# A change to a kernel

A Trainium2 kernel in Tile for eight cores. Each change is traced through the code before it is run; then its result is given, and at the end why.

## The inputs

From the reference program:

~~~python
D_MODEL = 1024
BATCH = 1
SEQ = 512
DEPTH = 2
N_A = DEPTH // 2
N_B = DEPTH - N_A
DIFF_HEADS = 8
DIFF_HEAD_DIM = 64
DIFF_V_DIM = 2 * DIFF_HEAD_DIM
DIFF_QK_WIDTH = DIFF_HEADS * 2 * DIFF_HEAD_DIM
DIFF_V_WIDTH = DIFF_HEADS * DIFF_V_DIM
MLA_HEADS = 8
MLA_NOPE = 128
MLA_ROPE = 64
MLA_V = 128
Q_LORA = 384
KV_LORA = 256
D_FF = 4 * D_MODEL
ROPE_THETA = 10000.0
EPS = 1e-6
SUBLN_EPS = 1e-5
Q_BLOCK = 128
kernel_name = "yoco_diffattn_mla_hybrid"
_drawn_inputs = setup_float32
def setup_float32(seed: int = 0) -> dict:
    key = jax.random.key(0)
    ks = jax.random.split(key, 24)
    return {
        "x": jax.random.normal(ks[0], (BATCH, SEQ, D_MODEL), jnp.float32),
        "attn_norm_g": _g(ks[1], (DEPTH, D_MODEL)),
        "w_qkv_a": _w(ks[2], (N_A, D_MODEL, 2 * DIFF_QK_WIDTH + DIFF_V_WIDTH), D_MODEL),
        "lambda_q1": 0.1 * jax.random.normal(ks[3], (N_A, DIFF_HEAD_DIM), jnp.float32),
        "lambda_k1": 0.1 * jax.random.normal(ks[4], (N_A, DIFF_HEAD_DIM), jnp.float32),
        "lambda_q2": 0.1 * jax.random.normal(ks[5], (N_A, DIFF_HEAD_DIM), jnp.float32),
        "lambda_k2": 0.1 * jax.random.normal(ks[6], (N_A, DIFF_HEAD_DIM), jnp.float32),
        "subln_g": _g(ks[7], (N_A, DIFF_V_DIM)),
        "w_o_a": _w(ks[8], (N_A, DIFF_V_WIDTH, D_MODEL), DIFF_V_WIDTH),
        "kv_in_norm_g": _g(ks[9], (D_MODEL,)),
        "w_dkv": _w(ks[10], (D_MODEL, KV_LORA + MLA_ROPE), D_MODEL),
        "kv_norm_g": _g(ks[11], (KV_LORA,)),
        "w_ukv": _w(ks[12], (KV_LORA, MLA_HEADS * (MLA_NOPE + MLA_V)), KV_LORA),
        "w_dq": _w(ks[13], (N_B, D_MODEL, Q_LORA), D_MODEL),
        "q_norm_g": _g(ks[14], (N_B, Q_LORA)),
        "w_uq": _w(ks[15], (N_B, Q_LORA, MLA_HEADS * (MLA_NOPE + MLA_ROPE)), Q_LORA),
        "w_o_b": _w(ks[16], (N_B, MLA_HEADS * MLA_V, D_MODEL), MLA_HEADS * MLA_V),
        "mlp_norm_g": _g(ks[17], (DEPTH, D_MODEL)),
        "w_up": _w(ks[18], (DEPTH, D_MODEL, D_FF), D_MODEL),
        "w_down": _w(ks[19], (DEPTH, D_FF, D_MODEL), D_FF),
        "final_norm_g": _g(ks[20], (D_MODEL,)),
    }
def setup_float32(seed=0):
    import zlib
    import numpy as np
    out = dict(_drawn_inputs(seed))
    spreads = {}
    factors = {'lambda_q1': 2.863,
     'lambda_q2': 8.0,
     'subln_g': 3.788,
     'kv_in_norm_g': 8.0,
     'kv_norm_g': 8.0,
     'q_norm_g': 8.0,
     'mlp_norm_g': 2.678,
     'final_norm_g': 2.941}
    for name, (base, spread) in spreads.items():
        noise = np.random.default_rng([zlib.crc32(name.encode()), seed]).standard_normal(out[name].shape)
        drawn = base * np.exp(spread * noise) if base else spread * noise
        out[name] = __import__('jax').numpy.asarray(drawn.astype(out[name].dtype))
    for name, factor in factors.items():
        out[name] = (out[name] * factor).astype(out[name].dtype)
    return out
def setup_inputs():
    return {k: jnp.asarray(v).astype(jnp.bfloat16) for k, v in setup_float32(0).items()}
~~~

## The kernel

This version passes the check below.

~~~python
import math
import numpy as np
import ml_dtypes
import concourse.bass as bass
from concourse.masks import make_identity
from concourse import mybir
F16 = mybir.dt.float16
F32 = mybir.dt.float32
BF = mybir.dt.bfloat16
AF = mybir.ActivationFunctionType
OP = mybir.AluOpType
AX = mybir.AxisListType
CORES = ("core_a", "core_b", "hbm")
GROUPS = [list(range(8))]
def input_shard_spec():
    return {
        "x": (None, CORES, None),
        "w_up": (None, None, CORES),
        "w_down": (None, CORES, None),
        "w_ukv": (None, CORES),
        "w_uq": (None, None, CORES),
    }
def _tables():
    pos = np.arange(512, dtype=np.float32)
    inv = (np.float32(10000.0) ** (-np.arange(0, 64, 2, dtype=np.float32) / np.float32(64))).astype(np.float32)
    ang = pos[None, :] * inv[:, None]
    c1, s1 = np.cos(ang), np.sin(ang)
    cs = np.concatenate([c1, c1, s1, s1], axis=0)
    eye = np.eye(128, dtype=np.float32)
    perm = np.zeros((128, 128), np.float32)
    for d in range(128):
        if d % 64 < 32:
            perm[d + 32, d] = -1.0
        else:
            perm[d - 32, d] = 1.0
    dup = np.tile(np.eye(64, dtype=np.float32), (2, 2))
    f16 = np.concatenate([eye, perm, 16.0 * eye, dup, cs], axis=1).astype(np.float16)
    rep4 = np.tile(np.eye(32, dtype=np.float32), (1, 4))
    sm = np.concatenate([c1, s1, rep4], axis=1).astype(np.float16)
    mask = np.where(np.arange(128)[None, :] > np.arange(128)[:, None], -1e30, 0.0).astype(np.float32)
    one = np.ones((128, 128), np.float32)
    bf = np.concatenate([mask, one / 128.0], axis=1).astype(ml_dtypes.bfloat16)
    return f16, bf, sm
def kernel(tc, ins, outs):
    nc = tc.nc
    V, A, T, G, SY = nc.vector, nc.scalar, nc.tensor, nc.gpsimd, nc.sync
    f16_np, bf_np, sm_np = _tables()
    f16_d = nc.inline_tensor(f16_np, name="tab_f16")
    sm_d = nc.inline_tensor(sm_np, name="tab_sm")
    bf_d = nc.inline_tensor(bf_np, name="tab_bf16")
    ET = mybir.EngineType
    EPS = 1e-6
    lam_init = 0.8 - 0.6 * math.exp(0.0)
    with tc.sbuf_pool(name="w", bufs=1) as W, tc.sbuf_pool(name="s", bufs=2) as S, \
            tc.psum_pool(name="pb", bufs=7) as PB, \
            tc.psum_pool(name="pm", bufs=1) as PM, \
            tc.manual_schedule(engines={ET.PE, ET.Activation, ET.DVE, ET.SP, ET.Pool}):
        def bank(name, dt=F32, shape=(128, 512)):
            return PB.tile(list(shape), dt, name=name, tag="bk")
        def small(name, shape=(128, 512), dt=F32):
            return PM.tile(list(shape), dt, name=name, tag="sm")
        def after(dma, comp):
            tc.add_manual_dep(dma.ins if hasattr(dma, "ins") else dma, comp.ins.name if hasattr(comp, "ins") else comp.name,
                              mybir.DependencyInfo(mybir.DependencyClass.Sync, mybir.DependencyReason.DATA),
                              reason="keep bulk loads away from the exchanges")
        xo = W.tile([64, 1024], BF, name="xo")
        pid = SY.partition_id()
        A.dma_start(xo[:], ins["x"][0])
        gA = W.tile([16, 128], BF, name="gA")
        A.dma_start(gA[:], ins["attn_norm_g"][:, :].rearrange("l (k p) -> (l k) p", p=128))
        smt = W.tile([32, 1152], F16, name="smt")
        A.dma_start(smt[:], sm_d[:, :])
        lq = W.tile([128, 4, 64], BF, name="lq")
        eyeb_t = W.tile([128, 128], BF, name="eyeb_t")
        make_identity(nc, eyeb_t[:])
        wq = W.tile([128, 8, 3, 128], BF, name="wq")
        def load_wq(j):
            return SY.dma_start(wq[:, :, j, :],
                                ins["w_qkv_a"][0, :, bass.ds(pid * 128 + 1024 * j, 128)]
                                .rearrange("(k p) c -> p k c", p=128))
        tf = W.tile([128, 1024], F16, name="tf")
        tbf = W.tile([128, 256], BF, name="tbf")
        load_wq(0)
        load_wq(1)
        gB = W.tile([38, 128], BF, name="gB")
        rows = {}
        r0 = 0
        wo = [W.tile([128, 8, 1024], BF, name="wo0", tag="wo"), None]
        wup = [W.tile([128, 8, 512], BF, name=f"wup{l}") for l in range(2)]
        wdn = [W.tile([128, 4, 1024], BF, name=f"wdn{l}") for l in range(2)]
        wdkv = W.tile([128, 8, 384], BF, name="wdkv")
        wdq = W.tile([128, 8, 384], BF, name="wdq")
        wukv = W.tile([128, 2, 256], BF, name="wukv")
        wuq = W.tile([128, 3, 256], BF, name="wuq")
        cso = W.tile([128, 64], F16, name="cso")
        def load_wo(l, key, h, n=4):
            v = ins[key].rearrange("l (h p) d -> p (l h) d", p=128)
            return SY.dma_start(wo[l][:, n * h:n * h + n, :], v[:, n * h:n * h + n, :])
        def load_up(l, h):
            v = ins["w_up"][l].rearrange("(k p) c -> p k c", p=128)
            return SY.dma_start(wup[l][:, 4 * h:4 * h + 4, :], v[:, 4 * h:4 * h + 4, :])
        def load_dn(l, h):
            v = ins["w_down"][l].rearrange("(k p) c -> p k c", p=128)
            return SY.dma_start(wdn[l][:, 2 * h:2 * h + 2, :], v[:, 2 * h:2 * h + 2, :])
        def load_rest(mm):
            after(load_wq(2), mm)
            SY.dma_start(tf[:, 0:256], f16_d[:, 0:256])
            SY.dma_start(tbf[:], bf_d[:, :])
            for hh in range(4):
                load_wo(0, "w_o_a", hh, 2)
            SY.dma_start(tf[:, 256:1024], f16_d[:, 256:1024])
            SY.dma_start(cso[:], f16_d[:, bass.ds(pid * 64 + 512, 64)])
            for h in range(2):
                load_up(0, h)
        eye16f, perm = tf[:, 0:128], tf[:, 128:256]
        eyex16, dup, cs = tf[:, 256:384], tf[:, 384:512], tf[:, 512:1024]
        maskb, one128b = tbf[:, 0:128], tbf[:, 128:256]
        eyeb = eyeb_t[:]
        zer = W.tile([128, 512], BF, name="zer")
        V.memset(zer[:], 0.0)
        A.preload_act_table_set("natural_log_exp_and_others")
        epst = W.tile([128, 3], F32, name="epst")
        V.memset(epst[:, 0:1], EPS)
        V.memset(epst[:, 1:2], 1e-5)
        V.memset(epst[:, 2:3], math.log(1000.0))
        oneb_t = W.tile([128, 128], BF, name="oneb_t")
        V.memset(oneb_t[:], 1.0)
        oneb = oneb_t[:]
        one16 = W.tile([1, 1], F16, name="one16")
        V.memset(one16[:], 1.0)
        def warm(n, cols=512):
            dm = bank("dm")
            for _ in range(n):
                T.matmul(dm[:, 0:cols], zer[:, 0:128], zer[:, 0:cols], start=True, stop=True)
        def rsqrt(out, in_, e, bias=0.0):
            n = in_.shape[-1]
            ln = S.tile([128, 256], F32, name="ln")
            A.activation(ln[:, 0:n], in_, AF.Ln, bias=epst[:, e:e + 1])
            A.activation(out, ln[:, 0:n], AF.Exp, scale=-0.5, bias=bias)
        warm(5)
        g_ps = small("g_ps", (128, 16), BF)
        T.transpose(g_ps[:], gA[:], eyeb[0:16, 0:16])
        gTA = W.tile([128, 16], F32, name="gTA")
        V.tensor_copy(gTA[:], g_ps[:])
        PIECES = [(0, 2), (4, 6), (2, 4), (6, 8)]
        XP = [(0, 2), (2, 5), (5, 8)]
        xR = [W.tile([128, hi - lo, 512], F16, name=f"xR{lo}") for lo, hi in XP]
        rx = W.tile([128, 8, 64], F16, name="rx")
        YP = [(0, 2), (2, 4), (4, 6), (6, 7), (7, 8)]
        oR = [W.tile([128, 8, 64], F16, name=f"oR{l}") for l in range(2)]
        hR = [[W.tile([128, 8, (hi - lo) * 64], F16, name=f"hR{l}{lo}") for lo, hi in PIECES] for l in range(2)]
        rR = [W.tile([128, 8, 64], F32, name=f"rR{l}") for l in range(2)]
        yR = [[W.tile([128, 8, (hi - lo) * 64], F16, name=f"yR{l}{lo}") for lo, hi in YP] for l in range(2)]
        cRk = W.tile([128, 2, 512], F16, name="cRk")
        cRq = W.tile([128, 3, 512], F16, name="cRq")
        rC = W.tile([128, 3, 512], F16, name="rC")
        fR = [W.tile([128, 8, 256], BF, name=f"fR{h}") for h in range(2)]
        shared = [t[:] for t in oR + rR + fR + [cRk, cRq, rC, rx] + xR] + [t[:] for l in hR + yR for t in l]
        with tc.collective(replica_groups=GROUPS, shared_outs=shared, sems=34) as cc:
            sems = iter(cc.sems)
            def bcast(dst, src, **pat):
                s = next(sems)
                inc = cc.remote_dma_broadcast_einops(dst[:], src, remote_sem=s, **pat)
                cc.wait_inc(s, inc, acquire=[dst[:]])
            def stats(sq, st):
                for k in range(8):
                    T.matmul(st, oneb, sq[:, k * 64:(k + 1) * 64], start=(k == 0), stop=(k == 7))
            xop = [bank("xop", BF, (128, 4, 64)) for _ in range(2)]
            xgo = W.tile([128, 8, 64], F16, name="xgo", tag="hn")
            xoT = W.tile([128, 512], BF, name="xoT")
            sqx = W.tile([128, 512], BF, name="sqx", tag="sqm")
            for k in range(8):
                T.transpose(xop[k // 4][:, k % 4, :], xo[:, k * 128:(k + 1) * 128], eyeb[0:64, 0:64])
            warm(2)
            for b in range(2):
                V.tensor_tensor(xgo[:, 4 * b:4 * b + 4, :], xop[b][:],
                                gTA[:, 4 * b:4 * b + 4].unsqueeze(2).to_broadcast([128, 4, 64]), OP.mult)
                A.activation(sqx[:, b * 256:(b + 1) * 256], xop[b][:].rearrange("p k t -> p (k t)"), AF.Square,
                             scale=1.0 / 32.0)
                V.tensor_copy(xoT[:, b * 256:(b + 1) * 256], xop[b][:].rearrange("p k t -> p (k t)"))
            stx = small("stx")
            for k in range(8):
                T.matmul(stx[:, 0:64], oneb, sqx[:, k * 64:(k + 1) * 64], start=(k == 0), stop=(k == 7))
                if k == 3:
                    warm(2)
            rxo = W.tile([128, 64], F16, name="rxo")
            rsqrt(rxo[:], stx[:, 0:64], 0)
            csp = [bank("csp") for _ in range(2)]
            for i in range(2):
                T.matmul(csp[i][:], smt[:, 1024:1152], smt[:, i * 512:(i + 1) * 512], start=True, stop=True)
            for pi, (lo, hi) in enumerate(XP):
                if pi == 2:
                    bcast(rx, rxo[:], repeat="R p f -> S p R f")
                bcast(xR[pi], xgo[:, lo:hi, :], repeat="R p j t -> S p j (R t)")
            warm(1)
            for i, nme in enumerate(["lambda_q1", "lambda_k1", "lambda_q2", "lambda_k2"]):
                G.dma_start(lq[:, i, :], ins[nme][0:1, :].to_broadcast([128, 64]))
            for key, ap, n in (("mlp", ins["mlp_norm_g"][:, :].rearrange("l (k p) -> (l k) p", p=128), 16),
                               ("kvin", ins["kv_in_norm_g"][:].rearrange("(k p) -> k p", p=128), 8),
                               ("fin", ins["final_norm_g"][:].rearrange("(k p) -> k p", p=128), 8),
                               ("kvn", ins["kv_norm_g"][:].rearrange("(k p) -> k p", p=128), 2),
                               ("qn", ins["q_norm_g"][:, :].rearrange("l (k p) -> (l k) p", p=128), 3),
                               ("sub", ins["subln_g"][:, :], 1)):
                G.dma_start(gB[r0:r0 + n, :], ap)
                rows[key] = (r0, n)
                r0 += n
            xk = [xR[pi][:, k - lo, :] for pi, (lo, hi) in enumerate(XP) for k in range(lo, hi)]
            rxv = rx[:].rearrange("p r t -> p (r t)")
            cosr = W.tile([128, 512], F16, name="cosr")
            sinr = W.tile([128, 512], F16, name="sinr")
            z = [bank(f"z{j}") for j in range(2)]
            rs0 = W.tile([128, 4], F32, name="rs0")
            for lo, hi in XP:
                for j in (1, 0):
                    for k in range(lo, hi):
                        mm = T.matmul(z[j][:], wq[:, k, j, :], xk[k], start=(k == 0), stop=(k == 7))
                        if k == 0 and j == 1:
                            load_rest(mm)
                if lo == 2:
                    rsp = small("rsp", (128, 4))
                    for b in range(4):
                        T.matmul(rsp[:, b:b + 1], rxv[0:1, b * 128:(b + 1) * 128], one16[:], start=True, stop=True)
            V.tensor_tensor(cosr[:], csp[0][:], rxv, OP.mult)
            V.tensor_tensor(sinr[:], csp[1][:], rxv, OP.mult)
            V.tensor_copy(rs0[:], rsp[:])
            gTB = W.tile([128, 38], F32, name="gTB")
            def gain(key, lo=0, n=None):
                s, cnt = rows[key]
                n = cnt if n is None else n
                return gTB[:, s + lo:s + lo + n]
            gsub = W.tile([128, 1], F32, name="gsub")
            lp = W.tile([128, 2, 64], F32, name="lp")
            ls = W.tile([128, 2], F32, name="ls")
            le = W.tile([128, 2], F32, name="le")
            nlam = W.tile([128, 1], F32, name="nlam")
            qr = W.tile([128, 512], F16, name="qr", tag="qr")
            kr = W.tile([128, 512], F16, name="kr", tag="kr")
            zt = {}
            for j in (1, 0):
                za = S.tile([128, 512], F16, name="za")
                zb = S.tile([128, 512], F16, name="zb")
                if j == 1:
                    zz = z[j][:]
                else:
                    zc = W.tile([128, 512], F16, name="zc", tag="sqm")
                    A.activation(zc[:], z[j][:], AF.Copy)
                    zz = zc[:]
                V.tensor_tensor(za[:], zz, cosr[:], OP.mult)
                V.tensor_tensor(zb[:], zz, sinr[:], OP.mult)
                zt[j] = (za, zb)
            v_sb = W.tile([128, 4, 128], F16, name="v_sb", tag="v")
            vp = bank("vp", F32, (128, 4, 128))
            def rope_out(j, dst, sc):
                zo = bank("zo")
                T.matmul(zo[:], eye16f, zt[j][0][:], start=True, stop=False)
                T.matmul(zo[:], perm, zt[j][1][:], start=False, stop=True)
                A.activation(dst[:], zo[:], AF.Copy, scale=sc)
            def vblock(b):
                for k in range(8):
                    T.matmul(vp[:, b, :], xk[k][:, b * 128:(b + 1) * 128], wq[:, k, 2, :],
                             start=(k == 0), stop=(k == 7))
            def vout(b, eng):
                if eng is A:
                    A.activation(v_sb[:, b, :], vp[:, b, :], AF.Copy, scale=rs0[:, b:b + 1])
                else:
                    V.tensor_scalar(v_sb[:, b, :], vp[:, b, :], rs0[:, b:b + 1], None, OP.mult)
            vblock(0)
            vout(0, A)
            rope_out(1, kr, 1.0)
            rope_out(0, qr, 0.125)
            vblock(1)
            vout(1, A)
            G.tensor_tensor(lp[:], lq[:, 0:4:2, :], lq[:, 1:4:2, :], OP.mult)
            p_t = {i: (i + 1) * 128 for i in range(4)}
            class Attn:
                def __init__(self, ncomp, sp, ap, scores, v, ob, tag, qs=None):
                    self.qs = qs
                    self.n, self.sp, self.ap, self.scores, self.v, self.ob = ncomp, sp, ap, scores, v, ob
                    self.l = W.tile([128, 4, 2], F32, name="l" + tag)
                    self.nm = W.tile([128, 4, 2], F32, name="nm" + tag)
                    self.r = W.tile([128, 4, 2], F32, name="r" + tag)
                    self.p = [W.tile([128, 2, p_t[i]], F16, name=f"p{i}{tag}", tag=f"p{i}") for i in range(4)]
                    self.dg = [W.tile([128, 2, 128], F16, name=f"dgs{i}{tag}", tag=f"dgs{i}") for i in range(4)]
                    self.at = [W.tile([128, p_t[i]], F16, name=f"at{i}{tag}", tag=f"at{i}") for i in range(4)]
                def S(self, i):
                    def mask(c):
                        T.matmul(self.sp[i][c][:, p_t[i] - 128:p_t[i]], eyeb, maskb, start=False, stop=True,
                                 skip_group_check=True)
                    for c in range(self.n):
                        self.scores(c, self.sp[i][c], i, p_t[i])
                        if i == 0:
                            mask(c)
                    for c in range(self.n):
                        if i:
                            mask(c)
                def mx(self, i):
                    for c in range(self.n):
                        V.tensor_reduce(self.nm[:, i, c:c + 1], self.sp[i][c], AX.X, OP.max, negate=True)
                    if self.qs is not None:
                        V.tensor_tensor(self.nm[:, i, 0:1], self.nm[:, i, 0:1], self.qs[:, i:i + 1], OP.mult)
                def ex(self, i):
                    for c in range(self.n):
                        A.activation(self.p[i][:, c, :], self.sp[i][c], AF.Exp, bias=self.nm[:, i, c:c + 1],
                                     scale=1.0 if self.qs is None else self.qs[:, i:i + 1],
                                     accum_out=self.l[:, i, c:c + 1])
                def rec(self, i):
                    n = self.n
                    V.reciprocal(self.r[:, i, 0:n], self.l[:, i, 0:n])
                    self.dgs(i)
                def recs(self, blocks, eng=None):
                    lo, hi = min(blocks), max(blocks) + 1
                    st = hi - 1 - lo if len(blocks) > 1 else 1
                    V.reciprocal(self.r[:, lo:hi:st, 0:self.n], self.l[:, lo:hi:st, 0:self.n])
                    for i in blocks:
                        self.dgs(i, eng)
                def dgs(self, i, eng=None):
                    n = self.n
                    V.tensor_scalar(self.dg[i][:, 0, :], eye16f, self.r[:, i, 0:1], None, OP.mult)
                    if n == 2:
                        (eng or G).tensor_scalar(self.dg[i][:, 1, :], eye16f, self.r[:, i, 1:2], nlam[:], OP.mult, OP.mult)
                def tr(self, i):
                    self.ap[i] = bank("ap")[:, 0:p_t[i]]
                    for kb in range(i + 1):
                        for c in range(self.n):
                            T.matmul(self.ap[i][:, kb * 128:(kb + 1) * 128], self.p[i][:, c, kb * 128:(kb + 1) * 128],
                                     self.dg[i][:, c, :], start=(c == 0), stop=(c == self.n - 1))
                def ev(self, i, eng):
                    if eng is A:
                        A.activation(self.at[i][:], self.ap[i], AF.Copy)
                    else:
                        V.tensor_copy(self.at[i][:], self.ap[i])
                def pv(self, i):
                    ob = self.ob[i // 2][:, (i % 2) * 128:(i % 2 + 1) * 128]
                    for kb in range(i + 1):
                        T.matmul(ob, self.v[:, kb, :],
                                 self.at[i][:, kb * 128:(kb + 1) * 128], start=(kb == 0), stop=(kb == i))
            onT = W.tile([128, 512], F16, name="onT", tag="onT")
            def s_diff(c, sp, i, n):
                T.matmul(sp, qr[c * 64:(c + 1) * 64, i * 128:(i + 1) * 128], kr[c * 64:(c + 1) * 64, 0:n],
                         start=True, stop=False, skip_group_check=True)
            sp = {3: [bank("sp3")[:] for _ in range(2)], 2: [bank("sp2")[:, 0:384] for _ in range(2)]}
            t10 = [bank("sp10") for _ in range(2)]
            sp[1] = [t[:, 0:256] for t in t10]
            sp[0] = [t[:, 256:384] for t in t10]
            a1 = Attn(2, sp, {}, s_diff, v_sb, None, "d")
            for i in (1, 3, 2, 0):
                a1.S(i)
            vblock(2)
            vblock(3)
            warm(5)
            a1.mx(1)
            a1.ex(1)
            a1.mx(3)
            a1.ex(3)
            V.tensor_reduce(ls[:], lp[:], AX.X, OP.add)
            A.activation(le[:], ls[:], AF.Exp)
            G.tensor_tensor(nlam[:], le[:, 1:2], le[:, 0:1], OP.subtract)
            G.tensor_scalar(nlam[:], nlam[:], lam_init, None, OP.subtract)
            a1.mx(2)
            a1.ex(2)
            a1.mx(0)
            a1.ex(0)
            a1.recs((1, 3))
            a1.tr(1)
            a1.tr(3)
            vout(2, V)
            vout(3, V)
            a1.ev(3, A)
            a1.recs((2,))
            a1.tr(2)
            a1.ev(1, V)
            a1.ev(2, A)
            a1.recs((0,), V)
            a1.tr(0)
            a1.ev(0, V)
            a1.ob = {1: bank("ob1"), 0: bank("ob0")}
            a1.pv(3)
            a1.pv(1)
            a1.pv(2)
            a1.pv(0)
            gB_ps = small("gB_ps", (128, 38), BF)
            T.transpose(gB_ps[:], gB[:], eyeb[0:38, 0:38])
            osq = W.tile([128, 512], BF, name="osq")
            orr = W.tile([128, 512], F32, name="orr")
            def subln_a(h, eng):
                sl = slice(h * 256, (h + 1) * 256)
                if eng is A:
                    A.activation(osq[:, sl], a1.ob[h][:, 0:256], AF.Square)
                else:
                    V.tensor_tensor(osq[:, sl], a1.ob[h][:, 0:256], a1.ob[h][:, 0:256], OP.mult)
            def subln_b(h):
                sl = slice(h * 256, (h + 1) * 256)
                ost = bank("ost")
                T.matmul(ost[:, 0:256], one128b, osq[:, sl], start=True, stop=True)
                lnt = S.tile([128, 256], F32, name="ln")
                A.activation(lnt[:], ost[:, 0:256], AF.Ln, bias=epst[:, 1:2])
                return lambda: A.activation(orr[:, sl], lnt[:], AF.Exp, scale=-0.5)
            def subln_c(h):
                sl = slice(h * 256, (h + 1) * 256)
                V.scalar_tensor_tensor(onT[:, sl], a1.ob[h][:, 0:256], gsub[:], orr[:, sl], OP.mult, OP.mult)
            subln_a(1, A)
            subln_a(0, A)
            V.tensor_copy(gTB[:], gB_ps[:])
            V.tensor_scalar(gsub[:], gain("sub"), 1.0 - lam_init, None, OP.mult)
            fin1 = subln_b(1)
            fin0 = subln_b(0)
            fin1()
            fin0()
            subln_c(1)
            subln_c(0)
            bcast(oR[0], onT[:], rearrange="R p (S t) -> S p R t")
            h = [bank(f"h{i}") for i in range(2)]
            for i in range(2):
                T.matmul(h[i][:, 0:256], eyeb, xoT[:, i * 256:(i + 1) * 256], start=True, stop=False,
                         skip_group_check=True)
            hv = [t[:, 0:256].rearrange("p (k t) -> p k t", k=4) for t in h]
            warm(8)
            def layer(l, gate, mid, post):
                sq = W.tile([128, 512], BF, name=f"sqm{l}", tag="sqm")
                hn = W.tile([128, 512], F16, name=f"hn{l}", tag="hn")
                for pi, (lo, hi) in enumerate(PIECES):
                    b = lo // 4
                    sl = slice((lo % 4) * 64, (lo % 4) * 64 + 128)
                    for cb in range(lo, hi):
                        for hh in range(8):
                            T.matmul(h[b][:, (cb % 4) * 64:(cb % 4 + 1) * 64],
                                     wo[l][:, hh, cb * 128:(cb + 1) * 128],
                                     oR[l][:, hh, :], start=False, stop=(hh == 7), skip_group_check=True)
                    V.tensor_tensor(hn[:, lo * 64:hi * 64].rearrange("p (k t) -> p k t", k=2),
                                    hv[b][:, lo % 4:lo % 4 + 2, :],
                                    gain("mlp", 8 * l + lo, 2).unsqueeze(2).to_broadcast([128, 2, 64]), OP.mult)
                    bcast(hR[l][pi], hn[:, lo * 64:hi * 64], repeat="R p f -> S p R f")
                for b in range(2):
                    A.activation(sq[:, b * 256:(b + 1) * 256], h[b][:, 0:256], AF.Square, scale=1.0 / 32.0)
                warm(1)
                ups = [bank("up") for _ in range(4)]
                def up_mm(f, pi, gated):
                    lo, hi = PIECES[pi]
                    for k in range(lo, hi):
                        mm = T.matmul(ups[f][:].rearrange("p (r t) -> p r t", r=8),
                                      wup[l][:, k, f * 128:(f + 1) * 128],
                                      hR[l][pi][:, :, (k - lo) * 64:(k - lo + 1) * 64],
                                      start=(k == 0), stop=(pi == 3 and k == hi - 1))
                        if gated and k == lo:
                            gate(pi, mm)
                for f in range(4):
                    up_mm(f, 0, f == 0)
                st = small("st")
                stats(sq, st[:, 0:64])
                rp = W.tile([128, 64], F32, name=f"rp{l}", tag="rp")
                rsqrt(rp[:], st[:, 0:64], 0)
                bcast(rR[l], rp[:], repeat="R p f -> S p R f")
                for f in range(4):
                    up_mm(f, 1, f == 0)
                for f in range(4):
                    up_mm(f, 2, f == 0)
                    up_mm(f, 3, False)
                act = [W.tile([128, 512], F16, name=f"act{l}{f}", tag=f"act{f}") for f in range(4)]
                rv = rR[l][:].rearrange("p r t -> p (r t)")
                for f in range(4):
                    t = S.tile([128, 512], F16, name="relu")
                    V.scalar_tensor_tensor(t[:], ups[f][:], 0.0, rv, OP.max, OP.mult)
                    A.activation(act[f][:], t[:], AF.Square, scale=0.25)
                def y_out(q, lo, c0, n, src, eng):
                    dst = y_t[q][:, :, c0, :] if n == 8 else y_t[q][:, lo:lo + n, c0, :]
                    if eng is A:
                        A.activation(dst, src.rearrange("p (s t) -> p s t", s=n), AF.Copy)
                    else:
                        V.tensor_copy(dst, src.rearrange("p (s t) -> p s t", s=n))
                mid(0)
                y_t = []
                for q, (lo, hi) in enumerate(YP):
                    n = hi - lo
                    y_t.append(W.tile([128, 8, n, 64], F16, name=f"y{l}{q}", tag=f"y{q}"))
                    yp = [bank("yp") for _ in range(2)]
                    def dn(c, f, cs, out):
                        T.matmul(out, wdn[l][:, f, (lo + c) * 128:(lo + c + 1) * 128], act[f][:, cs],
                                 start=(f == 0), stop=(f == 3), skip_group_check=True)
                    if n == 2:
                        order = [(c, f) for c in range(2) for f in range(3)] + [(0, 3), (1, 3)] if q == 0 else \
                            [(c, f) for c in range(2) for f in range(4)]
                        for c, f in order:
                            dn(c, f, slice(0, 512), yp[c][:])
                        y_out(q, 0, 0, 8, yp[0][:], A)
                        y_out(q, 0, 1, 8, yp[1][:], V)
                    else:
                        for c in range(2):
                            for f in range(4):
                                dn(0, f, slice(c * 256, (c + 1) * 256), yp[c][:, 0:256])
                        y_out(q, 0, 0, 4, yp[0][:, 0:256], V)
                        y_out(q, 4, 0, 4, yp[1][:, 0:256], A)
                    bcast(yR[l][q], y_t[q][:].rearrange("p s c t -> p s (c t)"), rearrange="R p S f -> S p R f")
                    mid(q + 1)
                pe = []
                for q, (lo, hi) in enumerate(YP):
                    n = (hi - lo) * 64
                    c0 = (lo % 4) * 64
                    for R in range(8):
                        T.matmul(h[lo // 4][:, c0:c0 + n], eyex16, yR[l][q][:, R, :], start=False,
                                 stop=(R == 7), skip_group_check=True)
                    if hi % 4 == 0:
                        pe.append(post(hi // 4 - 1))
                for fn in pe:
                    fn()
            def gate0(pi, mm):
                if pi < 2:
                    after(load_dn(0, pi), mm)
                if pi == 0:
                    return
                if pi == 1:
                    SY.dma_start(wdkv[:, :, 0:320], ins["w_dkv"].rearrange("(k p) c -> p k c", p=128))
                    return
                wo[1] = W.tile([128, 8, 1024], BF, name="wo1")
                d = [SY.dma_start(wdq[:], ins["w_dq"][0].rearrange("(k p) c -> p k c", p=128)),
                     SY.dma_start(wukv[:], ins["w_ukv"].rearrange("(k p) c -> p k c", p=128)),
                     SY.dma_start(wuq[:, :, 0:192], ins["w_uq"][0].rearrange("(k p) c -> p k c", p=128)),
                     load_wo(1, "w_o_b", 0)]
                after(d[0], mm)
            wukvg, wuqg = wukv[:].bitcast(F16), wuq[:].bitcast(F16)
            def rotate0(step):
                if step == 0:
                    G.tensor_scalar(wdkv[:, :, 320:352], wdkv[:, :, 288:320], -1.0, None, OP.mult)
                    G.tensor_copy(wdkv[:, :, 352:384], wdkv[:, :, 256:288])
                if step == 2:
                    G.tensor_scalar(wuq[:, :, 192:224], wuq[:, :, 160:192], -1.0, None, OP.mult)
                    G.tensor_copy(wuq[:, :, 224:256], wuq[:, :, 128:160])
                if step == 3:
                    for k in range(2):
                        V.tensor_scalar(wukvg[:, k, :], wukv[:, k, :], gain("kvn", k, 1), None, OP.mult)
                    for k in range(3):
                        V.tensor_scalar(wuqg[:, k, :], wuq[:, k, :], gain("qn", k, 1), None, OP.mult)
            hk = W.tile([128, 8, 64], F16, name="hk")
            hq = W.tile([128, 8, 64], F16, name="hq")
            sq2 = W.tile([128, 512], BF, name="sq2", tag="sqm")
            cpt = []
            JK = [(0, wdkv, 0), (1, wdkv, 128), (2, wdkv, 256)]
            JQ = [(0, wdq, 0), (1, wdq, 128), (2, wdq, 256)]
            def cp_mm(t, js, src, ks):
                for k in ks:
                    for j, wt, lo in js:
                        T.matmul(t[:, j, :], wt[:, k, lo:lo + 128], src[:, k, :], start=(k == 0 and j == 0),
                                 stop=(k == 7), skip_group_check=True)
            def post0(b):
                sl = slice(4 * b, 4 * b + 4)
                V.tensor_tensor(hk[:, sl, :], hv[b],
                                gain("kvin", 4 * b, 4).unsqueeze(2).to_broadcast([128, 4, 64]), OP.mult)
                if b == 1:
                    A.activation(sq2[:, 256:512], h[1][:, 0:256], AF.Square, scale=1.0 / 32.0)
                V.tensor_tensor(hq[:, sl, :], hv[b],
                                gTA[:, 8 + 4 * b:12 + 4 * b].unsqueeze(2).to_broadcast([128, 4, 64]), OP.mult)
                if b == 0:
                    A.activation(sq2[:, 0:256], h[0][:, 0:256], AF.Square, scale=1.0 / 32.0)
                def pe():
                    if b == 0:
                        cpt.append(bank("cpk", F32, (128, 3, 64)))
                        cp_mm(cpt[0], JK, hk, range(0, 4))
                    else:
                        cp_mm(cpt[0], JK, hk, range(4, 8))
                return pe
            layer(0, gate0, rotate0, post0)
            ck = cpt[0]
            cqa, cqb = bank("cqa", F32, (128, 2, 64)), bank("cqb", F32, (128, 1, 64))
            cp_mm(cqa, JQ[:2], hq, range(0, 4))
            JB = [(0, wdq, 256)]
            cp_mm(cqb, JB, hq, range(0, 4))
            st0, stc = bank("st0"), bank("stc")
            kps = small("kps")
            rp2 = W.tile([128, 64], F32, name="rp2", tag="rp")
            csq = W.tile([128, 5, 64], BF, name="csq")
            kk = W.tile([128, 64], F16, name="kk")
            cnk = W.tile([128, 2, 64], F16, name="cnk")
            cnq = W.tile([128, 3, 64], F16, name="cnq")
            crx = W.tile([128, 3, 64], F16, name="crx")
            A.activation(cnk[:], ck[:, 0:2, :], AF.Copy)
            bcast(cRk, cnk[:], repeat="R p j t -> S p j (R t)")
            cp_mm(cqa, JQ[:2], hq, range(4, 8))
            cp_mm(cqb, JB, hq, range(4, 8))
            A.activation(csq[:, 0:2, :], ck[:, 0:2, :], AF.Square, scale=1000.0 / 16.0)
            V.tensor_tensor(kk[:], ck[:, 2, :], cso[:], OP.mult)
            V.tensor_copy(cnq[:, 0:2, :], cqa[:])
            A.activation(csq[:, 4, :], cqb[:, 0, :], AF.Square, scale=1000.0 * 384.0 ** -0.5)
            V.tensor_copy(cnq[:, 2, :], cqb[:, 0, :])
            bcast(cRq, cnq[:], repeat="R p j t -> S p j (R t)")
            A.activation(csq[:, 2:4, :], cqa[:], AF.Square, scale=1000.0 * 384.0 ** -0.5)
            stats(sq2, st0[:, 0:64])
            T.matmul(kps[:, 0:64], dup, kk[:], start=True, stop=True)
            for g, lo, n in ((0, 0, 2), (1, 2, 3)):
                for k in range(8):
                    T.matmul(stc[:, g * 64:(g + 1) * 64], oneb, sq2[:, k * 64:(k + 1) * 64], start=(g == 0 and k == 0),
                             stop=False, skip_group_check=True)
                for j in range(lo + n - 1, lo - 1, -1):
                    T.matmul(stc[:, g * 64:(g + 1) * 64], oneb, csq[:, j, :], start=False, stop=(j == lo),
                             skip_group_check=True)
            rsqrt(rp2[:], st0[:, 0:64], 0)
            V.tensor_tensor(crx[:, 2, :], kps[:, 0:64], rp2[:], OP.mult)
            rsqrt(crx[:, 0:2, :].rearrange("p g t -> p (g t)"), stc[:, 0:128], 0, epst[:, 2:3])
            bcast(rC, crx[:], repeat="R p j t -> S p j (R t)")
            warm(2)
            sc = 192.0 ** -0.5
            knp = bank("knp")
            for k in range(2):
                mm1 = T.matmul(knp[:], wukvg[:, k, 0:128], cRk[:, k, :], start=(k == 0), stop=(k == 1))
            v2p = bank("v2p", F32, (128, 4, 128))
            for b in range(4):
                for k in range(2):
                    T.matmul(v2p[:, b, :], cRk[:, k, b * 128:(b + 1) * 128], wukvg[:, k, 128:256],
                             start=(k == 0), stop=(k == 1))
            d = [load_wo(1, "w_o_b", 1), load_up(1, 0), load_up(1, 1)]
            after(d[0], mm1)
            qr2 = W.tile([128, 512], F16, name="qr2")
            qn = W.tile([128, 512], F16, name="qn", tag="qr")
            knu = W.tile([128, 512], F16, name="knu")
            kn = W.tile([128, 512], F16, name="kn", tag="kr")
            v2u = W.tile([128, 4, 128], F16, name="v2u")
            v2 = W.tile([128, 4, 128], F16, name="v2", tag="v")
            A.activation(knu[:], knp[:], AF.Copy)
            V.tensor_copy(v2u[:], v2p[:])
            qps = {}
            for nme, lo in (("qrp", 128), ("qnp", 0)):
                for hh in range(2):
                    qps[nme, hh] = bank(nme)
                    sl = slice(hh * 256, (hh + 1) * 256)
                    for k in range(3):
                        T.matmul(qps[nme, hh][:, 0:256], wuqg[:, k, lo:lo + 128], cRq[:, k, sl],
                                 start=(k == 0), stop=(k == 2))
                    if lo:
                        V.tensor_tensor(qr2[:, sl], qps[nme, hh][:, 0:256], cs[:, sl], OP.mult)
                    else:
                        A.activation(qn[:, sl], qps[nme, hh][:, 0:256], AF.Copy)
            rcp = small("rcp", (128, 8))
            for g in range(2):
                for b in range(4):
                    T.matmul(rcp[:, 4 * g + b:4 * g + b + 1], rC[0:1, g, b * 128:(b + 1) * 128], one16[:],
                             start=True, stop=True)
            rcc = W.tile([128, 8], F32, name="rcc")
            V.tensor_tensor(kn[:], knu[:], rC[:, 0, :], OP.mult)
            A.activation(rcc[:, 4:8], rcp[:, 4:8], AF.Copy, scale=sc)
            A.activation(rcc[:, 0:4], rcp[:, 0:4], AF.Copy)
            for b in range(4):
                G.tensor_scalar(v2[:, b, :], v2u[:, b, :], rcc[:, b:b + 1], None, OP.mult)
            def s_mla(c, sp, i, n):
                T.matmul(sp, qn[:, i * 128:(i + 1) * 128], kn[:, 0:n], start=True, stop=False, skip_group_check=True)
                T.matmul(sp, qr2[:, i * 128:(i + 1) * 128], rC[:, 2, 0:n], start=False, stop=False,
                         skip_group_check=True)
            a2 = Attn(1, {i: [bank("spm")[:, 0:p_t[i]]] for i in (1, 3, 2, 0)}, {}, s_mla, v2, None, "m", qs=rcc[:, 4:8])
            for i in (1, 3, 2, 0):
                a2.S(i)
            warm(4)
            for i in (1, 3, 2):
                a2.mx(i)
                a2.ex(i)
            a2.recs((1,))
            a2.mx(0)
            a2.ex(0)
            a2.tr(1)
            a2.ev(1, V)
            a2.recs((3,))
            a2.tr(3)
            a2.ev(3, V)
            a2.recs((2,))
            a2.tr(2)
            a2.ev(2, A)
            a2.recs((0,))
            a2.tr(0)
            a2.ev(0, V)
            o2T = W.tile([128, 512], F16, name="o2T", tag="onT")
            a2.ob = {1: bank("ob1m"), 0: bank("ob0m")}
            a2.pv(1)
            a2.pv(3)
            a2.pv(2)
            a2.pv(0)
            A.activation(o2T[:, 256:512], a2.ob[1][:, 0:256], AF.Copy)
            V.tensor_copy(o2T[:, 0:256], a2.ob[0][:, 0:256])
            bcast(oR[1], o2T[:], rearrange="R p (S t) -> S p R t")
            warm(3)
            hf = W.tile([128, 8, 64], F16, name="hf", tag="hn")
            sq4 = W.tile([128, 512], BF, name="sq4", tag="sqm")
            fin = []
            def post1(b):
                if b == 0:
                    fin.append(bank("fp", F16, (128, 512)))
                    fin.append(bank("stf", F32, (128, 512)))
                sl = slice(4 * b, 4 * b + 4)
                A.activation(sq4[:, b * 256:(b + 1) * 256], h[b][:, 0:256], AF.Square, scale=1.0 / 32.0)
                V.tensor_tensor(hf[:, sl, :], hv[b],
                                gain("fin", 4 * b, 4).unsqueeze(2).to_broadcast([128, 4, 64]), OP.mult)
                def pe():
                    for cb in range(4 * b, 4 * b + 4):
                        for hh in range(2):
                            T.matmul(fin[1][hh * 64:(hh + 1) * 64, 0:1], sq4[:, cb * 64:(cb + 1) * 64], oneb[:, 0:1],
                                     start=(cb == 0), stop=(cb == 7), skip_group_check=True)
                    for cb in range(4 * b, 4 * b + 4):
                        T.transpose(fin[0][b * 64:(b + 1) * 64, (cb % 4) * 128:(cb % 4 + 1) * 128], hf[:, cb, :], eye16f)
                return pe
            def gate1(pi, mm):
                if pi == 0:
                    after(load_dn(1, 0), mm)
                    load_dn(1, 1)
            layer(1, gate1, lambda _: None, post1)
            fp, stf = fin
            rf = W.tile([128, 1], F32, name="rf")
            rsqrt(rf[:], stf[:, 0:1], 0)
            fs = W.tile([128, 512], BF, name="fs")
            V.tensor_scalar(fs[:, 0:256], fp[:, 0:256], rf[:], None, OP.mult)
            A.activation(fs[:, 256:512], fp[:, 256:512], AF.Copy, scale=rf[:])
            for h2 in range(2):
                bcast(fR[h2], fs[:, h2 * 256:(h2 + 1) * 256], repeat="R p f -> S p R f")
        ov = outs[0][0].rearrange("(r t) (h q c) -> h q t r c", t=64, h=2, q=2)
        for q in range(2):
            for hh in range(2):
                SY.dma_start(ov[hh, q], fR[q][hh * 64:(hh + 1) * 64, :, :])
~~~

## The check

Each version is built for the chip and then run in the instruction-level simulator with its race detector on. The run must end, and the outputs must be finite and agree with the reference within bounds. A version can fail by a data race, a semaphore race, a deadlock, NaN or inf, wrong values, a read of memory that it has not written, or a refusal by the build. The simulator fills memory that was never written with NaN and refuses most reads of bytes that still belong to an earlier tile. Tile gives a tile its slot at its first write; tiles of one tag take their slots in the order in which the code first writes them, while other ready work may be reordered; a deadlock over slots is found when the kernel is built.

## Change 1, to the kernel above

~~~diff
--- before.py
+++ after.py
@@ -341,7 +341,8 @@
             sp = {3: [bank("sp3")[:] for _ in range(2)], 2: [bank("sp2")[:, 0:384] for _ in range(2)]}
             t10 = [bank("sp10") for _ in range(2)]
             sp[1] = [t[:, 0:256] for t in t10]
-            sp[0] = [t[:, 256:384] for t in t10]
+            t0 = small("sp0")
+            sp[0] = [t0[:, 0:128], t0[:, 128:256]]
             a1 = Attn(2, sp, {}, s_diff, v_sb, None, "d")
             for i in (1, 3, 2, 0):
                 a1.S(i)
~~~

### Trace

1. One hunk. `sp[0] = [t[:, 256:384] for t in t10]` goes; `t0 = small("sp0")` and `sp[0] = [t0[:, 0:128], t0[:, 128:256]]` come in. Block 0's two score components move from two "bk" banks (columns 256:384) to one "sm" bank: pool PM, bufs=1, [128, 512] F32, 2048 bytes per partition. No semaphore, SBUF tile or operand shape is altered.

2. Space: PB holds 7 banks and PM holds 1, so 8 of 8 as before. A 512-column fp32 tile fills exactly one bank. Each slice is 128 wide, and p_t[0] = 128, so the mask's `p_t[i] - 128:p_t[i]` is 0:128 of each slice. In bounds.

3. Can the single "sm" slot jam? First writes run g_ps, stx, rsp, sp0, gB_ps, st, kps, rcp, and so on. sp0 is first written in `a1.S(0)`. Its predecessor rsp has its last reader in `V.tensor_copy(rs0[:], rsp[:])`, which V reaches after cosr and sinr. Those need csp and rx, and none of that waits on a score. The successor gB_ps is written after `a1.pv(0)`; sp0's last reader is `a1.ex(0)` on A. ex(0) needs S(0) and mx(0), both issued earlier. pv(0) itself already depends on ex(0) through p, dg and at. No cycle.

4. Do the "bk" slots suffer? vp plus two each of sp10, sp3 and sp2 make 7, and `warm(5)` asks for dm next. It must wait for a release. The t10 tiles now end at ex(1) instead of ex(0), and ex(1) needs S(1), already issued on PE, and mx(1). The release comes earlier, not later.

5. Does a second `start=True` in the shared bank spoil component 0? S(0) by hand: score c=0 with start clears the whole bank's bits and writes columns 0:128. `if i == 0: mask(c)` then adds maskb there at once, finding bits set. Score c=1 with start clears all bits again, leaves the data of 0:128 alone and overwrites 128:256; mask c=1 adds onto 128:256. The Trainium skill states on its PSUM page that first_mm clears bits and not data. Nothing accumulates into 0:128 after the second clear, so values hold. For i = 1, 2, 3 both scores precede both masks, but those components sit in separate banks.

6. Are V and A in one bank at once? mx(0) reduces 0:128, then 128:256; ex(0) for c=0 needs only nm[:, 0, 0], so A could read 0:128 while V reads 128:256 of the same bank. Formerly these were two banks. Both are slices of one tile t0, and Tile serializes any same-bank pair of two engines within a tensor. The first exponential waits for the second reduction: some time lost, no collision.

7. Row tiles: `qr[c * 64:(c + 1) * 64, ...]` puts score c=0 on array rows 0-63 and c=1 on rows 64-127, both K=64. The PSUM page warns that TensorE writes from different row tiles into one bank can collide, and queue order alone does not cover that case. Formerly each component had its own bank. Are the two adjacent now? The issue order is score0 (rows 0-63), mask0 (`eyeb, maskb`, K=128, all rows), score1 (rows 64-127), mask1 (all rows). mask0 occupies the rows of both neighbours and accumulates onto score0's own columns. The tensor engine page has matmuls start and complete in program order; mask0 stands wholly between the pair. Score1 shares array rows with mask0, so it cannot run beside it as a separate tile. Whether the detector takes the full-array matmul as a separator is not stated, leaving residual risk.

8. Unwritten memory: mx(0) and ex(0) read columns 0:256 of t0, all written in S(0). Columns 256:512 of t0 and t10 are never read. All readers use `self.sp[i][c]`, so no stale name remains. V and A may read PSUM fp32.

9. Weighing: slots, values and cross-engine access close. The riskiest new access is score c=1 into the bank that score c=0 wrote from another row tile; `if i == 0:` with `mask(c)` inside the first loop puts a full-array matmul between them. The forecast is a pass, with a bank conflict as the only serious alternative.

Verdict before the run: it passes the check (chance of passing: 77 in 100).

### Result

The version failed with a data race.

~~~text
concourse.bass_interp.WorkerRaceCondition: Worker process crashed during simulation: 1 (exit code 1), 2 (exit code 1), 3 (exit code 1), 4 (exit code 1), 5 (exit code 1), 6 (exit code 1), 7 (exit code 1), 8 (exit code 1)
Worker 1 raised bass_rust.PsumBankConflict: PSUM bank conflict (core 0): PE WRITE(sp0_349) and the earlier PE WRITE(sp0_349) both use PSUM bank 7, partitions 0-31, and nothing orders them: the earlier instruction is PE instruction #164 and engine PE is only synchronized with PE instructions through #122. PSUM collision: two Tensor Engine matmuls from different row tiles (stationary operands at SBUF partitions 0 and 64, tiling mode 64x128) write the same PSUM bank quadrant (partitions 0-127 and 0-127) without ordering. The PE array runs different row tiles of one tiling mode concurrently; on tr [cut]
Prior Instruction I-377 :  PE Matmult out=[dt.float32@sp0_349_set:[[512, 128], [1, 128]]] in=[dt.float16@kr_302_set:[[512, 64], [1, 128]], dt.float16@qr_301_set:[[512, 64], [1, 128]]] start_tensor_calc=True stop_tensor_calc=False tile_size=(64, 128) tile_position=(0, 0) ldweights=False  layer=timed_kernel
Current Instruction I-379 :  PE Matmult out=[dt.float32@sp0_349_set+128:[[512, 128], [1, 128]]] in=[dt.float16@kr_302_set+32768:[[512, 64], [1, 128]], dt.float16@qr_301_set+32768:[[512, 64], [1, 128]]] start_tensor_calc=True stop_tensor_calc=False tile_size=(64, 128) tile_position=(64, 0) ldweights=False  layer=timed_kernel
Prior Instruction Traceback:
File "kernel.py", line 348, in kernel
a1.S(i)
File "kernel.py", line 290, in S
self.scores(c, self.sp[i][c], i, p_t[i])
File "kernel.py", line 339, in s_diff
T.matmul(sp, qr[c * 64:(c + 1) * 64, i * 128:(i + 1) * 128], kr[c * 64:(c + 1) * 64, 0:n],
E
~~~

## Trying a fix

The message has two scores of block 0 in tile sp0_349, bank 7. The earlier, I-377, is PE #164 at row position (0, 0). The current, I-379, is at (64, 0), 128 columns on. PE is synchronized only through #122. They come from `qr[c * 64:(c + 1) * 64, ...]` for c=0 and c=1 in `s_diff`, issued as score, mask, score, mask. Step 7 trusted the full-array mask between them, but no wait separates the scores. The line `sp[0] = [t0[:, 0:128], t0[:, 128:256]]` put them in one bank. The repair can remove the second row tile or supply a wait. Zero-padded queries give both scores K=128 on one array tile and add no wait between them. Components of blocks 1, 2 and 3 have separate banks.

~~~diff
--- before.py
+++ after.py
@@ -336,5 +336,13 @@
                                  self.at[i][:, kb * 128:(kb + 1) * 128], start=(kb == 0), stop=(kb == i))
             onT = W.tile([128, 512], F16, name="onT", tag="onT")
+            qz = W.tile([128, 2, 128], F16, name="qz", tag="dgs0")
+            V.memset(qz[0:64, 1, :], 0.0)
+            V.memset(qz[64:128, 0, :], 0.0)
+            V.tensor_copy(qz[0:64, 0, :], qr[0:64, 0:128])
+            V.tensor_copy(qz[64:128, 1, :], qr[64:128, 0:128])
             def s_diff(c, sp, i, n):
+                if i == 0:
+                    T.matmul(sp, qz[:, c, :], kr[:, 0:n], start=True, stop=False, skip_group_check=True)
+                    return
                 T.matmul(sp, qr[c * 64:(c + 1) * 64, i * 128:(i + 1) * 128], kr[c * 64:(c + 1) * 64, 0:n],
                          start=True, stop=False, skip_group_check=True)
~~~

Both block 0 scores now use all 128 rows, so queue order suffices in sp0. The other component meets zeros and adds nothing. `qz` has the shape of `dg[0]` and shares tag "dgs0", adding no space; its last reads precede the maxima of block 0, while `dg[0]` is first written after them. All of `qz` is written. The remaining risk is V and A reading one bank, which Tile serializes, so a pass is likely. Chance of passing: 90 in 100.

The patched version passed the check.

The run confirms that one 128-row tile for both scores satisfies the detector; the patched version was not run on a chip. It cures the fault: the second row tile is gone from `sp0`, and both components stay there as the change wanted. It gives up the 64-row form of block 0's scores and adds two memsets and two copies on V, so those scores now also wait for V. No other printed place needs the same repair.

## Why change 1 failed

The rule that decides the case is on the PSUM page of the Trainium skill: different row tiles may not write one bank at the same time, and software must synchronize them. Disjoint columns do not help.

Before the change `[t[:, 256:384] for t in t10]` gave each component its own bank, so each bank met the scores of one row tile.

Harm on a chip is unclear. The PSUM page reports collisions and wrong sums for two row tiles of one tiling mode writing one bank and quadrant, while the tensor engine page has matmuls complete in program order. The case with a 128-row matmul between the two was not run on a chip.

The trace in hindsight. Step 7 went wrong. It found the exact pair and the rule, then closed the case with "mask0 stands wholly between the pair", while admitting that the detector's view of this "is not stated". Step 9 carried that into the forecast.

The step had itself noted that queue order does not cover different row tiles, yet the separator it relied on supplies no wait. It set program order of completion against the PSUM page's demand that software synchronize such writes. The patched version relies on queue order, but between matmuls on one and the same row tile, where it is enough.

Step 6 covered two different engines in the bank and says nothing about two PE writes. The counts in steps 2 to 4 hold.

To carry over. When a PSUM move puts outputs of matmuls from different row tiles of one tiling mode (here stationary operands at partitions 0 and 64) into one bank and quadrant, look for a real synchronization between them. A full-array matmul issued between the two did not satisfy the detector here.
